# Feed-forward layers around a convolution and gated-attention mixer, then cross-attention

A Trainium2 kernel in Tile, and a series of changes to it. Each change is traced through the code, then its result is given.

The kernel keeps sixteen activation tiles `xs` in SBUF and runs four phases over them: `ffn1`, `mixer`, `xattn` and `ffn2`. Weights arrive by DMA, and weights and activations are split into high and low parts, so that `mm3` forms each product from three matmuls, mostly into one of four `acc` banks; four `sm` banks serve sums, scores and transposes. In the mixer, convolution and head generators stand in `queues`, and `tick` advances them while the large matmuls are issued. A head builds its scores level by level over blocks of H tokens, writing them into `at` with `copy_predicated`. Tracked dependencies, slots per tag and, in some stretches, a fixed PE order arrange the work.

## The inputs

The reference program's inputs, by name, type and shape:

~~~text
x_prompt: float32 [1, 256, 2048]
x_sample: float32 [8, 8, 2048]
mem_prompt: float32 [1, 256, 2048]
state_hgrn: float32 [1, 8, 8, 128, 128]
state_conv: float32 [1, 8, 30, 1024]
cache_mem_k: float32 [1, 8, 256, 4, 128]
cache_mem_v: float32 [1, 8, 256, 4, 128]
norm_ffn1: float32 [1, 2048]
ffn1_w_gate: float32 [1, 2048, 5632]
ffn1_w_up: float32 [1, 2048, 5632]
ffn1_w_down: float32 [1, 5632, 2048]
norm_mix: float32 [1, 2048]
w_in: float32 [1, 2048, 6144]
hgrn_lb: float32 [2, 1024]
hgrn_gnorm: float32 [1, 128]
conv_w: float32 [1, 31, 1024]
conv_b: float32 [1, 1024]
conv_ln_g: float32 [1, 1024]
conv_ln_b: float32 [1, 1024]
w_out: float32 [1, 2048, 2048]
norm_xattn: float32 [1, 2048]
norm_mem: float32 [1, 2048]
xattn_wq: float32 [1, 2048, 512]
xattn_wk: float32 [1, 2048, 512]
xattn_wv: float32 [1, 2048, 512]
xattn_wo: float32 [1, 512, 2048]
norm_ffn2: float32 [1, 2048]
ffn2_w_gate: float32 [1, 2048, 5632]
ffn2_w_up: float32 [1, 2048, 5632]
ffn2_w_down: float32 [1, 5632, 2048]
norm_final: float32 [2048]
~~~

## The kernel

This version passes the check below. Parts that the changes do not touch are left out, as marked.

~~~python
import contextlib
import dataclasses
import numpy as np
import concourse.bacc as bacc
import concourse.bass as bass
import concourse.tile as tile
from concourse import bass_utils, mybir
F32 = mybir.dt.float32
F32R = mybir.dt.float32r
U8 = mybir.dt.uint8
AF = mybir.ActivationFunctionType
ALU = mybir.AluOpType
AX = mybir.AxisListType
P = 128
DM = 2048
KT = DM // P
FF = 5632
FT = FF // P
NP = 256
NS = 64
T = NP + NS
NSEQ = 8
TS = 8
NH = 8
NC = 8
TAPS = 31
PAD = TAPS - 1
USEQ = PAD + TS
UW = PAD + NP + NSEQ * USEQ
XH = 4
MEM = 256
XCUTS = ((0, 1), (1, 2), (2, 4), (4, 6), (6, 8), (8, 12), (12, 16))
HEAD = 5
EPS = 1e-6
PARTS = [8, 8, 8, 8, 8, 4]
LEVELS = [(0, T), (1, T), (2, T), (4, T), (8, NP), (16, NP), (32, NP), (64, NP)]
V_NORM = {"ffn1": 0, "mix": 16, "xattn": 32, "mem": 48, "ffn2": 64, "final": 80}
V_LB = 96
V_GN = 112
V_CB = 113
V_LG = 121
V_LBIAS = 129
V_CW = 137
V_TOT = V_CW + TAPS * NC
G_TOT = 2 * 3 * FT + 8 + 48 + 16 + 4 + 4
CRATE = 1.5
HRATE = 1.2
OUTPARTS = [list(range(7)), list(range(8, 16)) + [7]]
def out_order():
    for part, tiles in enumerate(OUTPARTS):
        behind = 0 if part else 4
        order = [(n, kt) for n in range(behind) for kt in tiles[:-1]] + [(n, tiles[-1]) for n in range(behind)]
        order += [(n, kt) for n in range(behind, KT) for kt in tiles]
        for n, kt in order:
            yield n, kt, kt == tiles[0], kt == tiles[-1], part
def mixer_order():
    convs = [("c", i) for i in range(NC)]
    heads = [("h", i) for i in range(NH)]
    return convs[:1] + [p for pair in zip(convs[1:], heads) for p in pair] + heads[-1:]
def restride(ap, offset, dims):
    base = ap.ap
    return dataclasses.replace(ap, offset=ap.offset + offset, ap=[list(base[0])] + [list(d) for d in dims])
def hymba(tc, A, O):
    nc = tc.nc
    count = [0]
    def tl(pool, shape, dt, tag, bufs):
        count[0] += 1
        return pool.tile(shape, dt, tag=tag, name=f"{tag}_{count[0]}", bufs=bufs)
    def after(ins, first):
        tc.add_manual_dep(
            ins.ins,
            first.ins.name,
            mybir.DependencyInfo(mybir.DependencyClass.NoSync, mybir.DependencyReason.DATA),
            reason="accumulation",
        )
    with (
        tc.tile_pool(name="const", bufs=1) as cp,
        tc.tile_pool(name="main", bufs=1) as mp,
        tc.tile_pool(name="psum", bufs=1, space=bass.MemoryType.PSUM) as pp,
    ):
        def phase(name):
            return tc.tile_pool(name=name, bufs=1, reuse_waits="tile")
        def acc():
            return tl(pp, [P, 512], F32, "acc", 4)
        def sm():
            return tl(pp, [P, 512], F32, "sm", 4)
        vec = cp.tile([P, V_TOT], F32, name="vec")
        x0 = cp.tile([P, KT + T], F32, name="x0")
        xparts = [x0[:, KT:].unsqueeze(1)]
        for k0, k1 in XCUTS[1:]:
            xparts.append(cp.tile([P, k1 - k0, T], F32, name=f"x{k0}"))
        xs = [xp[:, k - k0, :] for (k0, k1), xp in zip(XCUTS, xparts) for k in range(k0, k1)]
        ones = cp.tile([P, P], F32, name="ones")
        ident = cp.tile([P, P], F32, name="ident")
        eps = cp.tile([P, 1], F32, name="eps")
        msk = cp.tile([P, len(LEVELS), T], U8, name="msk")
        vmask = cp.tile([P, 2], F32, name="vmask")
        sel = cp.tile([P, NS], F32, name="sel")
        at = [cp.tile([P, T], F32, name=f"at{i}") for i in range(2)]
        lb = cp.tile([P, NH], F32, name="lb")
        oml = cp.tile([P, NH], F32, name="oml")
        noml = cp.tile([P, NH], F32, name="noml")
        kT = cp.tile([P, XH, MEM], F32, name="kT")
        vM = cp.tile([P, 2, 512], F32, name="vM")
        rmem = []
        def norm(name, k):
            c = V_NORM[name] + k
            return vec[:, c : c + 1]
        def split(hi, lo, src):
            nc.scalar.copy(hi, src)
            nc.vector.tensor_tensor(lo, src, hi.bitcast(F32), ALU.subtract)
        def pair(tag, w=T):
            return (tl(mp, [P, w], F32R, tag + "h", 16), tl(mp, [P, w], F32R, tag + "l", 17 if tag == "h" else 16))
        fetched = [0]
        units = []
        upos = [0]
        ahead = [4]
        def load(cuts=(0, 1024), queue=nc.sync):
            raw = tl(mp, [P, 1024], F32, "raw", 3)
            g, u = divmod(fetched[0], 2)
            for a, b in zip(cuts, cuts[1:]):
                (nc.sync if a else queue).dma_start(raw[:, a:b], A["w"][g, :, u * 1024 + a : u * 1024 + b])
            fetched[0] += 1
            return raw
        def halves():
            units.append((tl(mp, [P, 1024], F32R, "whi", 4), tl(mp, [P, 1024], F32R, "wlo", 4)))
            return units[-1]
        early = []
        def fetch():
            with tc.high_priority():
                raw = early.pop(0) if early else load()
                split(*halves(), raw)
        def unit():
            while len(units) < 2 * G_TOT and len(units) < upos[0] + ahead[0]:
                fetch()
            u = units[upos[0]]
            units[upos[0]] = None
            upos[0] += 1
            return u
        queues = []
        def pump():
            for q in queues:
                q["due"] = q.get("due", 0) + q["rate"]
                while q["due"] >= 1:
                    q["due"] -= 1
                    while q["jobs"]:
                        try:
                            with tc.high_priority() if q.get("first") else contextlib.nullcontext():
                                next(q["jobs"][0])
                            break
                        except StopIteration:
                            q["jobs"].pop(0)
        def drain():
            while any(q["jobs"] for q in queues):
                pump()
            queues.clear()
        mms = [0]
        pace = [4]
        def tick(n):
            mms[0] += n
            if mms[0] >= pace[0]:
                mms[0] -= pace[0]
                pump()
        def mm3(out, w, kk, xh, xl, first, last):
            hi = w[0][:, kk * P : (kk + 1) * P]
            lo = w[1][:, kk * P : (kk + 1) * P]
            nc.tensor.matmul(out, hi, xh, start=first, stop=False)
            nc.tensor.matmul(out, hi, xl, start=False, stop=False)
            nc.tensor.matmul(out, lo, xh, start=False, stop=last)
            tick(1)
        def strip(xg, ps, between=None):
            for half in range(2):
                if half and between is not None:
                    between()
                w = unit()
                for kk in range(8):
                    k = half * 8 + kk
                    mm3(ps, w, kk, *xg[k], k == 0, k == KT - 1)
        def root(r, ps, n):
            v = tl(mp, [P, r.shape[-1]], F32, "sq", 2)
            a = sm()[:, : r.shape[-1]]
            nc.scalar.activation(r, ps, AF.Sqrt, bias=eps, scale=1.0 / n)
            nc.scalar.activation(v, ps, AF.Identity, bias=eps, scale=1.0 / n)
            nc.vector.reciprocal(r, r)
            nc.scalar.activation(a, r, AF.Square)
            nc.vector.scalar_tensor_tensor(a, v, -0.5, a, ALU.mult, ALU.mult)
            nc.vector.scalar_tensor_tensor(r, a, 1.5, r, ALU.add, ALU.mult)
        class Stat:
            def __init__(self, tail=False):
                self.n = 0
                self.tail = tail
            def add(self, x):
                if self.n == 0:
                    self.total = tl(mp, [P, T], F32, "ssq", 1)
                    nc.scalar.activation(self.total, x, AF.Square)
                else:
                    s = tl(mp, [P, T], F32, "sq", 2)
                    nc.scalar.activation(s, x, AF.Square)
                    if self.n < KT - 1 or not self.tail:
                        nc.vector.tensor_tensor(self.total, self.total, s, ALU.add)
                    else:
                        self.last = s
                self.n += 1
            def rstd(self):
                ps = sm()
                nc.tensor.matmul(ps[:, :T], ones, self.total, start=True, stop=not self.tail)
                if self.tail:
                    nc.tensor.matmul(ps[:, :T], ones, self.last, start=False, stop=True)
                r = tl(mp, [P, T], F32, "r", 1)
                root(r, ps[:, :T], DM)
                return r
        def scaled_split(k, name, gain=None):
            h, l = pair("xg")
            gain = norm(name, k) if gain is None else gain
            nc.scalar.activation(h, xs[k], AF.Copy, scale=gain)
            nc.vector.scalar_tensor_tensor(l, xs[k], gain, h.bitcast(F32), ALU.mult, ALU.subtract)
            return h, l
        def ffn(pool, xg, done, head, setup=None, close=None):
            def gate(pg, r):
                t = tl(pool, [P, T], F32, "fa", 2)
                nc.vector.tensor_tensor(t, pg[:, :T], r, ALU.mult)
                nc.scalar.activation(t, t, AF.Silu)
                nc.vector.tensor_tensor(t, t, r, ALU.mult)
                return t
            def up(pu, t):
                hp = pair("h")
                h = tl(pool, [P, T], F32, "fb", 2)
                nc.vector.tensor_tensor(h, pu[:, :T], t, ALU.mult)
                split(*hp, h)
                return hp
            for pi, np_ in enumerate(PARTS):
                last_part = pi == len(PARTS) - 1
                hs = []
                if pi == 0:
                    r, strips_ = head(xg)
                    for pg, pu in strips_:
                        t = gate(pg, r)
                        if pu is None:
                            pu = acc()
                            strip(xg, pu[:, :T])
                        hs.append(up(pu, t))
                while len(hs) < np_:
                    if last_part and close is not None:
                        close(len(hs))
                    pg = acc()
                    strip(xg, pg[:, :T])
                    t = gate(pg, r)
                    pu = acc()
                    strip(xg, pu[:, :T])
                    hs.append(up(pu, t))
                w = None
                if last_part and close is not None:
                    close(np_)
                late = []
                for n in range(KT):
                    if n * np_ % 8 == 0:
                        w = unit()
                    ps = acc()
                    if last_part and n < 2:
                        late.append(ps)
                        for kk in range(np_ - 1):
                            mm3(ps[:, :T], w, n * np_ + kk, *hs[kk], kk == 0, False)
                        if n == 0:
                            continue
                        for m, ps in enumerate(late):
                            mm3(ps[:, :T], w, m * np_ + np_ - 1, *hs[np_ - 1], False, True)
                            nc.vector.scalar_tensor_tensor(xs[m], ps[:, :T], 0.5, xs[m], ALU.mult, ALU.add)
                            done(m)
                        continue
                    for kk in range(np_):
                        mm3(ps[:, :T], w, n * np_ % 8 + kk, *hs[kk], kk == 0, kk == np_ - 1)
                    nc.vector.scalar_tensor_tensor(xs[n], ps[:, :T], 0.5, xs[n], ALU.mult, ALU.add)
                    if last_part:
                        done(n)
                if pi == 0 and setup is not None:
                    setup(pool)
        def first_strips(xg):
            with tc.manual_schedule():
                nc.gpsimd.memset(ones, 1.0)
                nc.gpsimd.memset(eps, EPS)
                warm = sm()
                for _ in range(7):
                    nc.tensor.matmul(warm[:, :P], ones, ones, start=True, stop=True)
                table = cp.tile([P, 1], F32, name="table")
                nc.scalar.copy(table, eps)
                nc.sync.dma_start(x0, A["x"][:, : KT + T])
                def load_x(i, queue):
                    k0, k1 = XCUTS[i]
                    queue.dma_start(xparts[i].rearrange("p a b -> p (a b)"), A["x"][:, KT + k0 * T : KT + k1 * T])
                nblocks = KT * HEAD
                raws = [load((0, 256, 512, 1024), nc.scalar)]
                load_x(1, nc.sync)
                raws.append(load())
                load_x(2, nc.sync)
                raws.append(load())
                parts = list(range(3, len(XCUTS)))
                sq = []
                def x_tile(k):
                    if k:
                        xg.append(scaled_split(k, "ffn1", x0[:, k : k + 1]))
                    else:
                        h, l = pair("xg")
                        gain = x0[:, :1]
                        nc.vector.tensor_scalar(h, xs[0], gain, None, ALU.mult)
                        nc.vector.scalar_tensor_tensor(l, xs[0], gain, h.bitcast(F32), ALU.mult, ALU.subtract)
                        xg.append((h, l))
                def square(k):
                    if k == 0:
                        sq.append(tl(mp, [P, T], F32, "ssq", 1))
                        nc.scalar.activation(sq[0], xs[0], AF.Square)
                    else:
                        q = tl(mp, [P, T], F32, "sq", 2)
                        nc.scalar.activation(q, xs[k], AF.Square)
                        nc.vector.tensor_tensor(sq[0], sq[0], q, ALU.add)
                def cast(u, a, b):
                    if a == 0:
                        halves()
                    hi, lo = units[u]
                    split(hi[:, a:b], lo[:, a:b], raws[u][:, a:b])
                    if b == 1024:
                        if fetched[0] < nblocks // 8 + 4:
                            raws.append(load())
                        if parts:
                            load_x(parts.pop(0), nc.sync)
                        if len(raws) == 8:
                            nc.sync.dma_start(vec, A["vec"])
# ... lines 327 to 360 left out
        def setup(fp):
            nc.sync.dma_start(ident, A["ident"])
            nc.sync.dma_start(vmask, A["vmask"])
            nc.sync.dma_start(sel, A["sel"])
            for i0 in range(0, len(LEVELS), 3):
                i1 = min(i0 + 3, len(LEVELS))
                t = tl(fp, [P, 3, T], F32, "t4k", 2)
                nc.sync.dma_start(t[:, : i1 - i0], A["msk"][:, i0:i1, :])
# ... lines 369 to 373 left out
            lmax = cp.tile([P, NH], F32, name="lmax")
            le0 = cp.tile([P, NH], F32, name="le0")
            le1 = cp.tile([P, NH], F32, name="le1")
# ... lines 377 to 385 left out
            nc.vector.tensor_scalar(noml, lb, 1.0, None, ALU.subtract)
            mtot = tl(fp, [P, 1024], F32, "mtot", 1)
            for g in range(4):
                m = fp.tile([P, 4, MEM], F32, name=f"mem{g}")
                mems.append(m)
                flat = m.rearrange("p a b -> p (a b)")
                nc.sync.dma_start(flat, A["mem"][:, g, :])
                if g == 0:
                    nc.scalar.activation(mtot, flat, AF.Square)
                else:
                    s = tl(fp, [P, 1024], F32, "t4k", 2)
                    nc.scalar.activation(s, flat, AF.Square)
                    nc.vector.tensor_tensor(mtot, mtot, s, ALU.add)
            nc.vector.tensor_tensor(mtot[:, :512], mtot[:, :512], mtot[:, 512:], ALU.add)
            nc.vector.tensor_tensor(mtot[:, :MEM], mtot[:, :MEM], mtot[:, MEM:512], ALU.add)
            ps = sm()
            nc.tensor.matmul(ps[:, :MEM], ones, mtot[:, :MEM], start=True, stop=True)
            rmem.append(fp.tile([P, MEM], F32, name="rmem"))
            root(rmem[0], ps[:, :MEM], DM)
        with phase("ffn1") as fp:
            stat1 = Stat(True)
            mpairs = []
            def mem_tiles(n):
                for k in range(len(mpairs), n):
                    mx = mems[k // 4][:, k % 4, :]
                    nc.vector.scalar_tensor_tensor(mx, mx, norm("mem", k), rmem[0], ALU.mult, ALU.mult)
                    mpairs.append(pair("h", MEM))
                    split(*mpairs[k], mx)
            order = contextlib.ExitStack()
            def close(n):
                if n == PARTS[-1]:
                    order.enter_context(tc.manual_schedule(engines={mybir.EngineType.PE}))
                else:
                    mem_tiles(3 * n)
            ffn(fp, [], lambda n: stat1.add(xs[n]), first_strips, setup, close)
            mem_tiles(KT)
            pv = [acc() for _ in range(4)]
            xg = []
            for k in range(KT):
                mh, ml = mpairs[k]
                w = unit()
                for mt in range(2):
                    a = slice(mt * P, (mt + 1) * P)
                    for i in range(2):
                        b = slice(i * 512, i * 512 + 512)
                        ps = pv[2 * i + mt]
                        nc.tensor.matmul(ps, mh[:, a], w[0][:, b], start=k == 0, stop=False)
                        nc.tensor.matmul(ps, mh[:, a], w[1][:, b], start=False, stop=False)
                        nc.tensor.matmul(ps, ml[:, a], w[0][:, b], start=False, stop=k == KT - 1)
                if k == 2:
                    r = stat1.rstd()
                    for n in range(KT):
                        t = tl(fp, [P, T], F32, "gt", 2)
                        nc.vector.scalar_tensor_tensor(t, xs[n], norm("mix", n), r, ALU.mult, ALU.mult)
                        hp = pair("xg")
                        split(*hp, t)
                        xg.append(hp)
            for mt in range(2):
                nc.scalar.copy(vM[:, mt, :], pv[mt])
            nc.sync.dma_start(O["mv"], vM)
            kM = tl(fp, [P, 2, 512], F32, "t4k", 2)
            for mt in range(2):
                nc.scalar.copy(kM[:, mt, :], pv[2 + mt])
            nc.sync.dma_start(O["mk"], kM)
            order.close()
        with phase("mixer") as wk:
            def tmp(tag, bufs=2, w=T):
                return tl(wk, [P, w], F32, tag, bufs)
            ones_r = wk.tile([P, P], F32R, name="ones_r")
            nc.scalar.copy(ones_r, ones)
            qpad = wk.tile([P, NSEQ, 32], F32, name="qpad")
            nc.gpsimd.memset(qpad, 0.0)
            qks = wk.tile([P, 2, P], F32, name="qks")
            nc.gpsimd.memset(qks, 0.0)
            kpad = qks[:, 1, :]
            vpad = wk.tile([P, P], F32, name="vpad")
            nc.gpsimd.memset(vpad, 0.0)
            dws = [None] * NC
            csum = []
            oc = [None] * KT
            def keys():
                for h in range(XH):
                    ps = sm()
                    for mt in range(2):
                        s = slice(mt * P, (mt + 1) * P)
                        nc.tensor.transpose(ps[:, s], kM[:, mt, h * P : (h + 1) * P], ident)
                    nc.scalar.copy(kT[:, h, :], ps[:, :MEM])
            def conv_in(c):
                u = tl(wk, [P, UW], F32, "u", 3)
                nc.gpsimd.memset(u[:, :PAD], 0.0)
                nc.sync.dma_start(u[:, PAD + NP :], A["conv"][c])
                pa, pb = acc(), acc()
                strip(xg, pa[:, :T])
                if c == 0:
# ... lines 480 to 491 left out
                nc.sync.dma_start(O["conv"][c], u[:, NP:])
                return u, us
            def conv_taps(c, u, us):
                dw = tl(mp, [P, T], F32, "hl", 17)
                ds = dw[:, NP:].rearrange("p (s j) -> p s j", j=TS)
                cb = vec[:, V_CB + c : V_CB + c + 1]
                c0 = V_CW + c * TAPS
                wide = restride(vec[:, c0 : c0 + TAPS], 0, [[0, 2], [0, TS], [1, TAPS]])
                for j in range(TAPS):
                    cw = vec[:, c0 + j : c0 + j + 1]
# ... lines 502 to 555 left out
            def head_in(h):
# ... lines 557 to 575 left out
                nc.scalar.copy(vT[:, P:NP], restride(pi, NP - 1, [[-1, P]]))
                nc.scalar.copy(vT[:, NP:], pi[:, NP:T])
                late["v"] = vT
                pg = acc()
                strip(xg, pg[:, :T])
                gt = tmp("gt")
                nc.scalar.activation(gt, pg[:, :T], AF.Silu)
                late["g"] = gt
            def spread(dst, src):
                nc.scalar.copy(restride(dst, 0, [[16, NSEQ], [1, TS]]), restride(src, 0, [[TS, NSEQ], [1, TS]]))
            def level_of(H):
                if H == 2:
                    return 8, [[16, NSEQ], [2, 2], [1, 2]], [[TS, NSEQ], [4, 2], [1, 2]]
                return (0 if H == 4 else 12), [[16, NSEQ], [1, 4]], [[TS, NSEQ], [1 if H == 4 else 2, 4]]
            def backwards(src, tag):
                out = tl(wk, [P, P], F32, tag, 1)
                nc.scalar.copy(out, restride(src, NP - 1, [[-1, P]]))
                return out
            def to_tokens(srcs, tag, bufs):
                ps = sm()
                n = len(srcs)
                for b, src in enumerate(srcs):
                    nc.tensor.transpose(ps[:, b * P : (b + 1) * P], src, ident)
                out = tl(wk, [P, n, P], F32, tag, bufs)
                nc.scalar.copy(out.rearrange("p a b -> p (a b)"), ps[:, : n * P])
                return out
            def head(h, s0, f, qk, late):
                q, k = qk[:, :T], qk[:, T:]
                a = at[h % 2]
                fall = tmp("fall", 2)
                fp = f
                foff = 0
                yield
                dh, dl = tl(wk, [P, T], F32R, "oh", 1), tl(wk, [P, T], F32R, "ol", 1)
                nc.vector.tensor_tensor(fall, q, k, ALU.mult)
                split(dh, dl, fall)
                yield
                for i, (H, w) in enumerate(LEVELS):
                    g = sm()
                    if H == 0:
                        nc.tensor.matmul(g[:, :T], ones_r, dh, start=True, stop=False)
                        nc.tensor.matmul(g[:, :T], ones_r, dl, start=False, stop=True)
                    else:
                        kc = tl(wk, [P, P], F32, "kc", 2)
                        for off, src in ((0, restride(k, 0, [[2 * H, P // 2 // H], [1, H]])),
                                         (H, restride(k, NP - 1 - H, [[-2 * H, P // 2 // H], [-1, H]]))):
                            nc.scalar.copy(restride(kc, off, [[2 * H, P // 2 // H], [1, H]]), src)
                        nc.tensor.matmul(
                            g[:, :P], kc, restride(q, H, [[2 * H, P // H], [1, H]]), start=True, stop=True
                        )
                        if w == T:
                            to, cols, toks = level_of(H)
                            nc.scalar.copy(restride(qks[:, 0, :], to, cols), restride(q, NP + H, toks))
                            nc.scalar.copy(restride(kpad, to, cols), restride(k, NP, toks))
                        if H == 8:
                            nc.tensor.matmul(g[:, P:NP], kpad, qks[:, 0, :], start=True, stop=True)
                    if H == 0:
                        nc.vector.tensor_tensor(q, q, f, ALU.mult)
                    else:
                        nb = w // (2 * H)
                        dst = restride(qk, H, [[T - H, 2], [2 * H, nb], [1, H]])
                        mul = restride(fp, 0, [[1, 2], [2, nb], [0, H]])
                        nc.vector.tensor_tensor(dst, dst, mul, ALU.mult)
                        nf = fall[:, foff : foff + nb]
                        nc.vector.tensor_tensor(nf, restride(fp, 0, [[2, nb]]), restride(fp, 1, [[2, nb]]), ALU.mult)
                        if H == 4:
                            f8 = foff + NP // 8
                        fp = nf
                        foff += nb
                    if H == 0:
                        nc.vector.copy_predicated(a, msk[:, i, :], g[:, :T])
                    else:
                        nc.vector.copy_predicated(
                            *(restride(z, H, [[2 * H, P // H], [1, H]]) for z in (a, msk[:, i, :])),
                            g[:, :P].rearrange("p (a b) -> p a b", b=H),
                        )
                    if H == 8:
                        for j in (1, 2, 3):
                            to, cols, toks = level_of(LEVELS[j][0])
                            nc.vector.copy_predicated(
                                *(restride(z, NP + LEVELS[j][0], toks) for z in (a, msk[:, j, :])), restride(g, P + to, cols)
                            )
                    yield
                    yield
                f128 = foff - NP // P
                nc.scalar.copy(
                    restride(qpad.rearrange("p a b -> p (a b)"), 0, [[64, 4], [40, 2], [1, TS]]),
                    restride(q, NP, [[2 * TS, 4], [TS, 2], [1, TS]]),
                )
                spread(kpad, k[:, NP:])
                ket = to_tokens((k[:, :P], backwards(k, "kb"), kpad), "ket", 1)
                yield
                v = late["v"]
# ... lines 669 to 674 left out
                def masked():
                    for i in range(2):
                        nc.scalar.activation(vm[:, i, :], vt[:, 2, :], AF.Copy, scale=vmask[:, i : i + 1])
                def scaled():
                    for i in range(NSEQ):
                        nc.scalar.activation(s0[:, i, :], s0[:, i, :], AF.Copy, scale=fall[:, f8 + i : f8 + i + 1])
# ... lines 681 to 684 left out
                for i2 in range(2):
                    for c in range(4):
                        i = 2 * c + i2
                        rows = slice(32 * c, 32 * c + 32)
                        nc.tensor.matmul(
# ... lines 690 to 693 left out
                            stop=i2 == 1,
                            tile_position=(0, 32 * c),
                        )
                xi = tl(wk, [P, P], F32, "xi", 1)
                nc.scalar.copy(xi, px[:, :P])
                yield
                if h == NH - 1:
                    yield
                po = sm()
                first = nc.tensor.matmul(po[:, :P], vt[:, 0, :], a[:, :P], start=True, stop=False, skip_group_check=True)
                def more(*args):
                    after(nc.tensor.matmul(*args, start=False, stop=True, skip_group_check=True), first)
                more(po[:, P:NP], vt[:, 1, :], a[:, P:NP])
                more(po[:, NP:T], vt[:, 2, :], a[:, NP:])
                more(po[:, NP:T], xi, sel)
                yield
                if h < NH - 1:
                    scaled()
                pu = sm()
                st = tl(wk, [P, 2, P], F32, "st", 1)
                for b in range(2):
                    nc.tensor.matmul(pu[:, b * P : (b + 1) * P], ket[:, b, :], vt[:, b, :], start=True, stop=True)
                yield
                nc.vector.tensor_copy(st[:, 0, :], pu[:, :P])
                nc.vector.scalar_tensor_tensor(
                    st[:, 1, :], st[:, 0, :], fall[:, f128 + 1 : f128 + 2], pu[:, P:NP], ALU.mult, ALU.add
                )
                nc.sync.dma_start(O["sp"][h], st[:, 1, :])
                if h == NH - 1:
                    masked()
                    scaled()
                yield
                more(po[:, P:NP], st[:, 0, :], q[:, P:NP])
                yield
                o2 = tmp("vT")
                nc.scalar.activation(o2, po[:, :T], AF.Square)
                pn = [sm()[:, : 2 * P], sm()[:, : 2 * P], sm()[:, : 2 * P], acc()[:, : 2 * P]]
                for c in range(4):
                    rows = slice(32 * c, 32 * c + 32)
                    nc.tensor.matmul(
                        pn[c],
                        ket[rows, 2, :],
                        vm[rows].rearrange("p a b -> p (a b)"),
                        start=True,
                        stop=True,
                        tile_position=(32 * c, 0),
                    )
                for c in range(4):
                    so = s0[:, 2 * c : 2 * c + 2, :].rearrange("p a b -> p (a b)")
                    nc.vector.tensor_tensor(so, so, pn[c], ALU.add)
                nc.sync.dma_start(O["ss"][h], s0)
                yield
                oh, ol = tl(wk, [P, T], F32R, "oh", 1), tl(wk, [P, T], F32R, "ol", 1)
                split(oh, ol, o2)
                yield
                ps = sm()
                nc.tensor.matmul(ps[:, :T], ones_r, oh, start=True, stop=False)
                nc.tensor.matmul(ps[:, :T], ones_r, ol, start=False, stop=True)
                root(o2, ps[:, :T], P)
                yield
                nc.vector.tensor_tensor(o2, po[:, :T], o2, ALU.mult)
                nc.vector.scalar_tensor_tensor(o2, o2, vec[:, V_GN : V_GN + 1], late["g"], ALU.mult, ALU.mult)
                oc[h] = pair("h")
                split(*oc[h], o2)
            hq = {"rate": HRATE, "jobs": []}
            cq = {"rate": CRATE, "jobs": []}
            queues.extend([hq, cq])
            for kind, i in mixer_order():
                if kind == "c":
                    cq["jobs"].append(conv_taps(i, *conv_in(i)))
                    if i == NC - 1:
                        cq["jobs"].append(conv_norm())
                else:
                    head_in(i)
            while len(hq["jobs"]) > 1:
                pump()
            order = contextlib.ExitStack()
            order.enter_context(tc.manual_schedule(engines={mybir.EngineType.PE}))
            hq["first"] = True
            stat = Stat(True)
            xg = []
            open_ = {}
            for i, (n, kt, first, last, part) in enumerate(out_order()):
                if part and queues:
                    drain()
                    order.close()
                if i % 8 == 0:
                    w = unit()
                if first:
                    open_[n] = acc()
                mm3(open_[n][:, :T], w, i % 8, *oc[kt], first, last)
                if last:
                    nc.vector.tensor_tensor(xs[n], open_.pop(n)[:, :T], xs[n], ALU.add)
                    if part:
                        xg.append(scaled_split(n, "xattn"))
                        stat.add(xs[n])
        with phase("xattn") as ap:
            scale = float(128.0**-0.5)
# ... lines 792 to 795 left out
            pm = ap.tile([P, 1024], F32, name="pm")
            nc.gpsimd.memset(pm, 0.0)
            for h in range(XH):
                qm = ap.tile([P, NSEQ, 32], F32, name=f"qm{h}")
# ... lines 800 to 802 left out
            def load_kv(name, j):
                for g in range(4):
                    t = tl(ap, [P, 1024], F32, "kv", 8)
                    nc.sync.dma_start(t, A[name][j, g])
                    kv[name, j, g] = t
            def exps(ps, out, n, sums):
                mx = tl(ap, [P, n], F32, f"mx{n}", 2)
                nc.vector.tensor_reduce(mx, ps, AX.X, ALU.max)
                nc.vector.tensor_scalar(mx, mx, -scale, None, ALU.mult)
                for j in range(n):
                    nc.scalar.activation(
                        out[:, j, :], ps[:, j, :], AF.Exp, bias=mx[:, j : j + 1], scale=scale, accum_out=sums[:, j : j + 1]
                    )
                nc.vector.reciprocal(sums, sums)
            def qstrip(h):
                ps = acc()
                strip(xg, ps[:, :T], (lambda: roots.append(stat.rstd())) if h == 0 else None)
                q = tl(ap, [P, T], F32, "q", XH)
                nc.vector.tensor_tensor(q, ps[:, :T], roots[0], ALU.mult)
                nc.gpsimd.tensor_copy(
                    restride(qms[h].rearrange("p a b -> p (a b)"), 0, [[128, 2], [40, 4], [1, TS]]),
                    restride(q, NP, [[32, 2], [TS, 4], [1, TS]]),
                )
                qs.append(q)
                os_.append(pair("h"))
# ... lines 828 to 930 left out
        with phase("ffn2") as fp:
            stat, stat1 = Stat(), Stat(True)
            def head(xg):
                pg, pu = acc(), acc()
                strip(xg, pg[:, :T])
                for k in range(KT):
                    stat.add(xs[k])
                strip(xg, pu[:, :T])
                return stat.rstd(), [(pg, pu)]
            def last(n):
                stat1.add(xs[n])
                if n < KT - 1:
                    nc.scalar.activation(xs[n], xs[n], AF.Copy, scale=norm("final", n))
                if n == 1:
                    warm = cp.tile([P, 1], F32, name="warm")
                    nc.scalar.activation(warm, stat1.total[:, :1], AF.Sqrt)
# ... lines 947 to 986 left out
def strips(w):
    k, n = w.shape
    a = w.reshape(k // P, P, n // P, P).transpose(2, 1, 0, 3)
    return a.reshape(n // P, P, k)
def downs(w):
    out = []
    f0 = 0
    for np_ in PARTS:
        a = w[f0 * P : (f0 + np_) * P].reshape(np_, P, KT, P).transpose(2, 1, 0, 3)
        g = 16 // np_
        a = a.reshape(KT // g, g, P, np_ * P).transpose(0, 2, 1, 3)
        out.append(a.reshape(KT // g, P, 2048))
        f0 += np_
    return out
# ... lines 1001 to 1036 left out
    def cols(v):
        return v.reshape(-1, P).T
# ... lines 1039 to 1091 left out
OUTS = {
# ... lines 1093 to 1099 left out
def kernel(**inputs):
    arrays = {"in_" + k: v for k, v in pack(inputs).items()}
    nc = bacc.Bacc("TRN2", target_bir_lowering=False, num_devices=1, dynamic_dma_scratch_size=1024)
    A = {
        k[3:]: nc.dram_tensor(k, v.shape, mybir.dt.from_np(v.dtype), kind="ExternalInput").ap()
        for k, v in arrays.items()
    }
    O = {k: nc.dram_tensor("out_" + k, s, F32, kind="ExternalOutput").ap() for k, s in OUTS.items()}
# ... lines 1108 to 1125 left out
~~~

## The check

Each version is built for the chip and then run in the instruction-level simulator with its race detector on. The run must end, and the outputs must be finite and agree with the reference within bounds. A version can fail by a data race (a PSUM bank conflict among them), a semaphore race, a deadlock, NaN or inf, wrong values, a read of memory that it has not written, or a refusal by the build. The simulator fills memory that was never written with NaN and refuses most reads of bytes that still belong to an earlier tile. Tile gives a tile its slot at its first write; tiles of one tag take their slots in the order in which the code first writes them, while other ready work may be reordered; a deadlock over slots is found when the kernel is built.

## Change 1, to the kernel above

This one passes the check and is taken as given; a later change starts from it.

~~~diff
--- before.py
+++ after.py
@@ -460,6 +460,8 @@
             kpad = qks[:, 1, :]
             vpad = wk.tile([P, P], F32, name="vpad")
             nc.gpsimd.memset(vpad, 0.0)
+            scores = sm()
+            nc.vector.memset(scores, 0.0)
             dws = [None] * NC
             csum = []
             oc = [None] * KT
@@ -611,8 +613,9 @@
                 split(dh, dl, fall)
                 yield
                 for i, (H, w) in enumerate(LEVELS):
-                    g = sm()
+                    g = scores[:, i % 2 * 256 : i % 2 * 256 + 256]
                     if H == 0:
+                        g = sm()
                         nc.tensor.matmul(g[:, :T], ones_r, dh, start=True, stop=False)
                         nc.tensor.matmul(g[:, :T], ones_r, dl, start=False, stop=True)
                     else:
@@ -620,15 +623,33 @@
                         for off, src in ((0, restride(k, 0, [[2 * H, P // 2 // H], [1, H]])),
                                          (H, restride(k, NP - 1 - H, [[-2 * H, P // 2 // H], [-1, H]]))):
                             nc.scalar.copy(restride(kc, off, [[2 * H, P // 2 // H], [1, H]]), src)
-                        nc.tensor.matmul(
-                            g[:, :P], kc, restride(q, H, [[2 * H, P // H], [1, H]]), start=True, stop=True
-                        )
+                        for c in range(4):
+                            if H >= 32:
+                                n = 2 * H if H == 32 else P
+                                b = c // 2 if H == 64 else (0, 3, 1, 2)[c]
+                                qc, gc = [n * b + H, [[1, H]]], [H * b, [[1, H]]]
+                            else:
+                                qc = [32 * c + H, [[224 - 64 * c, 2], [2 * H, 16 // H], [1, H]]]
+                                gc = [16 * c, [[112 - 32 * c, 2], [H, 16 // H], [1, H]]]
+                            rows = slice(32 * c, 32 * c + 32)
+                            nc.tensor.matmul(
+                                restride(g[rows], *gc), kc[:, rows], restride(q, *qc), start=True, stop=True, tile_position=(0, 32 * c)
+                            )
                         if w == T:
                             to, cols, toks = level_of(H)
                             nc.scalar.copy(restride(qks[:, 0, :], to, cols), restride(q, NP + H, toks))
                             nc.scalar.copy(restride(kpad, to, cols), restride(k, NP, toks))
                         if H == 8:
-                            nc.tensor.matmul(g[:, P:NP], kpad, qks[:, 0, :], start=True, stop=True)
+                            for c in range(4):
+                                rows = slice(32 * c, 32 * c + 32)
+                                nc.tensor.matmul(
+                                    g[rows, P + 32 * c : P + 32 * c + 32],
+                                    kpad[:, rows],
+                                    qks[:, 0, rows],
+                                    start=True,
+                                    stop=True,
+                                    tile_position=(0, 32 * c),
+                                )
                     if H == 0:
                         nc.vector.tensor_tensor(q, q, f, ALU.mult)
                     else:
@@ -727,7 +748,7 @@
                 yield
                 o2 = tmp("vT")
                 nc.scalar.activation(o2, po[:, :T], AF.Square)
-                pn = [sm()[:, : 2 * P], sm()[:, : 2 * P], sm()[:, : 2 * P], acc()[:, : 2 * P]]
+                pn = [sm()[:, : 2 * P], sm()[:, : 2 * P], scores[:, : 2 * P], acc()[:, : 2 * P]]
                 for c in range(4):
                     rows = slice(32 * c, 32 * c + 32)
                     nc.tensor.matmul(
~~~

## Change 2, to the kernel above

This one passes the check and is taken as given; a later change starts from it.

~~~diff
--- before.py
+++ after.py
@@ -91,6 +91,7 @@
             xparts.append(cp.tile([P, k1 - k0, T], F32, name=f"x{k0}"))
         xs = [xp[:, k - k0, :] for (k0, k1), xp in zip(XCUTS, xparts) for k in range(k0, k1)]
         ones = cp.tile([P, P], F32, name="ones")
+        ones_r = cp.tile([P, P], F32R, name="ones_r")
         ident = cp.tile([P, P], F32, name="ident")
         eps = cp.tile([P, 1], F32, name="eps")
         msk = cp.tile([P, len(LEVELS), T], U8, name="msk")
@@ -185,6 +186,16 @@
             nc.scalar.activation(a, r, AF.Square)
             nc.vector.scalar_tensor_tensor(a, v, -0.5, a, ALU.mult, ALU.mult)
             nc.vector.scalar_tensor_tensor(r, a, 1.5, r, ALU.add, ALU.mult)
+        def total_of(*srcs):
+            ps = sm()[:, : srcs[0].shape[-1]]
+            hs = []
+            for src in srcs:
+                two = [tl(mp, [P, src.shape[-1]], F32R, "sq", 2) for _ in range(2)]
+                split(*two, src)
+                hs += two
+            for i, z in enumerate(hs):
+                nc.tensor.matmul(ps, ones_r, z, start=i == 0, stop=i == len(hs) - 1)
+            return ps
         class Stat:
             def __init__(self, tail=False):
                 self.n = 0
@@ -202,12 +213,9 @@
                         self.last = s
                 self.n += 1
             def rstd(self):
-                ps = sm()
-                nc.tensor.matmul(ps[:, :T], ones, self.total, start=True, stop=not self.tail)
-                if self.tail:
-                    nc.tensor.matmul(ps[:, :T], ones, self.last, start=False, stop=True)
+                ps = total_of(self.total, *([self.last] if self.tail else []))
                 r = tl(mp, [P, T], F32, "r", 1)
-                root(r, ps[:, :T], DM)
+                root(r, ps, DM)
                 return r
         def scaled_split(k, name, gain=None):
             h, l = pair("xg")
@@ -283,6 +291,7 @@
                     nc.tensor.matmul(warm[:, :P], ones, ones, start=True, stop=True)
                 table = cp.tile([P, 1], F32, name="table")
                 nc.scalar.copy(table, eps)
+                nc.scalar.copy(ones_r, ones)
                 nc.sync.dma_start(x0, A["x"][:, : KT + T])
                 def load_x(i, queue):
                     k0, k1 = XCUTS[i]
@@ -398,12 +407,11 @@
                     nc.vector.tensor_tensor(mtot, mtot, s, ALU.add)
             nc.vector.tensor_tensor(mtot[:, :512], mtot[:, :512], mtot[:, 512:], ALU.add)
             nc.vector.tensor_tensor(mtot[:, :MEM], mtot[:, :MEM], mtot[:, MEM:512], ALU.add)
-            ps = sm()
-            nc.tensor.matmul(ps[:, :MEM], ones, mtot[:, :MEM], start=True, stop=True)
+            ps = total_of(mtot[:, :MEM])
             rmem.append(fp.tile([P, MEM], F32, name="rmem"))
-            root(rmem[0], ps[:, :MEM], DM)
+            root(rmem[0], ps, DM)
         with phase("ffn1") as fp:
-            stat1 = Stat(True)
+            stat1 = Stat()
             mpairs = []
             def mem_tiles(n):
                 for k in range(len(mpairs), n):
@@ -451,8 +459,6 @@
         with phase("mixer") as wk:
             def tmp(tag, bufs=2, w=T):
                 return tl(wk, [P, w], F32, tag, bufs)
-            ones_r = wk.tile([P, P], F32R, name="ones_r")
-            nc.scalar.copy(ones_r, ones)
             qpad = wk.tile([P, NSEQ, 32], F32, name="qpad")
             nc.gpsimd.memset(qpad, 0.0)
             qks = wk.tile([P, 2, P], F32, name="qks")
@@ -770,7 +776,7 @@
             order = contextlib.ExitStack()
             order.enter_context(tc.manual_schedule(engines={mybir.EngineType.PE}))
             hq["first"] = True
-            stat = Stat(True)
+            stat = Stat()
             xg = []
             open_ = {}
             for i, (n, kt, first, last, part) in enumerate(out_order()):
~~~

## Change 3, to the kernel above

~~~diff
--- before.py
+++ after.py
@@ -33,7 +33,7 @@
 HEAD = 5
 EPS = 1e-6
 PARTS = [8, 8, 8, 8, 8, 4]
-LEVELS = [(0, T), (1, T), (2, T), (4, T), (8, NP), (16, NP), (32, NP), (64, NP)]
+LEVELS = [(0, T), (1, T), (2, T), (4, T), (8, NP), (16, NP), (32, NP)]
 V_NORM = {"ffn1": 0, "mix": 16, "xattn": 32, "mem": 48, "ffn2": 64, "final": 80}
 V_LB = 96
 V_GN = 112
@@ -44,11 +44,11 @@
 V_TOT = V_CW + TAPS * NC
 G_TOT = 2 * 3 * FT + 8 + 48 + 16 + 4 + 4
 CRATE = 1.5
-HRATE = 1.2
+HRATE = 1.15
 OUTPARTS = [list(range(7)), list(range(8, 16)) + [7]]
 def out_order():
     for part, tiles in enumerate(OUTPARTS):
-        behind = 0 if part else 4
+        behind = 0 if part else 3
         order = [(n, kt) for n in range(behind) for kt in tiles[:-1]] + [(n, tiles[-1]) for n in range(behind)]
         order += [(n, kt) for n in range(behind, KT) for kt in tiles]
         for n, kt in order:
~~~

The change drops the 64 entry from `LEVELS`, lowers `HRATE`, and lets three output groups rather than four run behind in `out_order`. Two things are to be checked: whether the groups in `open_` leave `pn` its `acc` slot under the fixed PE order, and whether the remaining levels supply every score in `at` and every product in `fall` that `head` reads, `f128` included.

`OUTPARTS[0]` has seven tiles. With `behind` at 3, groups 0 to 2 take six products each and stay open until `oc[6]`; later groups open and close one at a time. `acc` has four slots, so three open groups leave one for `pn`. Its `so` add on VectorE returns that slot without waiting for any open group, and the fixed PE order closes no circle there.

From H = 1 to 32, `nb` is 160, 80, 40, 16, 8 and 4, so `foff` ends at 308 and `f128` is 306. Entries 304 to 307 are products over 64 tokens. `fall[:, f128 + 1 : f128 + 2]` is thus the decay of tokens 192 to 255, while `st[:, 1, :]` needs that of 128 to 255. Keys 0 to 63 and 128 to 191 also never get their sibling block's decay before `ket`, so `O["sp"]` is wrong. No iteration scores queries 64 to 127 against keys 0 to 63, or 192 to 255 against 128 to 191, and queries 192 to 255 lack a factor against `st[:, 0, :]`. The prompt output is wrong; samples use only the `T`-wide levels, which remain.

Verdict: it gives wrong values.

Result: the version gave wrong values.

~~~text
output 0 (1, 256, 2048): relative error 1.832e-01 (under 2e-2 is asked for); farthest at (0, 192, 1019): 2.7731499671936035 for -2.0196073055267334
output 1 (8, 8, 2048): relative error 2.169e-06 (under 2e-2 is asked for); farthest at (6, 4, 1302): 0.6551148891448975 for 0.6550999283790588
output 2 (1, 1, 8, 128, 128): relative error 9.908e-01 (under 2e-2 is asked for); farthest at (0, 0, 0, 95, 34): 1.0208570957183838 for -1.679294466972351
output 3 (1, 1, 30, 1024): relative error 5.936e-07 (under 2e-2 is asked for); farthest at (0, 0, 20, 561): -1.9980077743530273 for -1.9980107545852661
output 4 (1, 1, 256, 4, 128): relative error 4.496e-07 (under 2e-2 is asked for); farthest at (0, 0, 13, 0, 15): -1.3647745847702026 for -1.3647773265838623
[cut]
~~~

## Change 4, on top of change 2

~~~diff
--- before.py
+++ after.py
@@ -213,9 +213,12 @@
                         self.last = s
                 self.n += 1
             def rstd(self):
-                ps = total_of(self.total, *([self.last] if self.tail else []))
+                ps = sm()
+                nc.tensor.matmul(ps[:, :T], ones, self.total, start=True, stop=not self.tail)
+                if self.tail:
+                    nc.tensor.matmul(ps[:, :T], ones, self.last, start=False, stop=True)
                 r = tl(mp, [P, T], F32, "r", 1)
-                root(r, ps, DM)
+                root(r, ps[:, :T], DM)
                 return r
         def scaled_split(k, name, gain=None):
             h, l = pair("xg")
~~~

The change returns `rstd` to plain matmuls of `ones` with `self.total` and, under a tail, `self.last`, leaving `total_of` to the memory norm alone. Two things are to be checked: whether `self.total` and `self.last` together hold all sixteen squares for each way `Stat` is built, and whether the `sq` tiles of `total_of` and `root` all get slots in the order written.

`add` keeps a square out of `self.total` only when `self.tail` is set and `self.n` is 15. The `Stat()` objects of `ffn1`, the mixer and `ffn2` thus hold sixteen squares in `self.total`, and one matmul with `start=True` and `stop=True` sums them. `Stat(True)` in `ffn2` holds fifteen there and one in `self.last`; `rstd` is not called on it, and the matmuls at the end of `ffn2` add both into the same `ps`. Both ways give all sixteen.

`sq` has two slots. For the memory norm, `total_of` has one source, `mtot[:, :MEM]`, hence two `sq` tiles. The low part's subtraction reads the high part, and both are freed by their `ones_r` matmuls, with no third tile first. `root` writes `v` from `ps`, so only after those matmuls. In `rstd`, each square ahead is freed by its add on VectorE, and the matmul of `self.total` precedes any read of `ps`. Under `ffn1`'s fixed PE order the `ones` matmul waits for adds fed by matmuls that stand earlier. No first write waits on a later `sq` tile.

Verdict: it passes the check.

Result: the version passed the check.

## Change 5, on top of change 1

~~~diff
--- before.py
+++ after.py
@@ -748,7 +748,7 @@
                 yield
                 o2 = tmp("vT")
                 nc.scalar.activation(o2, po[:, :T], AF.Square)
-                pn = [sm()[:, : 2 * P], sm()[:, : 2 * P], scores[:, : 2 * P], acc()[:, : 2 * P]]
+                pn = [sm()[:, : 2 * P], sm()[:, : 2 * P], sm()[:, : 2 * P], acc()[:, : 2 * P]]
                 for c in range(4):
                     rows = slice(32 * c, 32 * c + 32)
                     nc.tensor.matmul(
~~~

The change gives the third `pn` tile a fresh `sm` tile in place of `scores`, which stays allocated. Two things are to be checked: whether an `sm` slot can come free for that tile's first write while `scores`, `po` and the earlier `pn` tiles hold theirs, and whether row-tiled matmuls that are in flight together always write different PSUM banks.

`sm` has four slots. `scores` keeps one across the heads, and `po` keeps one until `nc.vector.tensor_tensor(o2, po[:, :T], o2, ALU.mult)`. `pn` asks for three more with no `yield` between them, so no conv tile stands between them in the tag's order. The version it starts from already finds a slot for `pn[0]`. That slot returns once the first `so` add has read it, and the add needs only the first row-tile matmul and the scaled `s0`, no later `sm` tile. In the last head's fixed PE order that matmul stands ahead of the third, so `pn[2]` gets a slot, and its own add returns it.

The Trainium skill's PSUM page forbids different row tiles to access one bank at the same time. A `[P, 512]` F32 tile is one 2 KiB bank, so tiles that hold slots together differ, and `pn[3]` is in `acc`. Where a `pn` tile reuses an earlier `pn` bank, its first write waits for that tile's add, which waited for that tile's matmul to complete. Two row tiles never write one bank together.

Verdict: it passes the check.

Result: the version passed the check.
